# A change to a kernel

A Trainium2 kernel in raw Bass. Each change is traced through the code before it is run; then its result is given, and at the end why.

## The inputs

From the reference program:

~~~python
D_MODEL = 1024
BATCH = 1
SEQ = 512
DEPTH = 1
CHUNK = 64
HEAD_DIM = 64
SWA_Q_HEADS = 8
SWA_KV_HEADS = 2
SWA_WINDOW = 128
WINDOW_CHUNKS = SWA_WINDOW // CHUNK
SWA_BLOCK = 128
FOX_HEADS = 4
SB_HEADS = 4
ATTN_BLOCK = 128
MIX_HEADS = SWA_Q_HEADS + FOX_HEADS + SB_HEADS
MIX_WIDTH = MIX_HEADS * HEAD_DIM
A_Q = SWA_Q_HEADS * HEAD_DIM
A_KV = SWA_KV_HEADS * HEAD_DIM
B_W = FOX_HEADS * HEAD_DIM
C_W = SB_HEADS * HEAD_DIM
IN_SPLITS = (A_Q, A_KV, A_KV, B_W, B_W, B_W, FOX_HEADS, C_W, C_W, C_W)
IN_WIDTH = A_Q + 2 * A_KV + 3 * B_W + FOX_HEADS + 3 * C_W
N_EXPERTS = 32
TOP_K = 4
D_EXPERT = D_MODEL
SWIGLU_LIMIT = 7.0
SWIGLU_ALPHA = 1.702
EXPERT_BLOCK = 256
EPS = 1e-5
kernel_name = "hybrid_chunk_causal_swa_fox_stickbreak_moe"
_drawn_inputs = setup_inputs
def setup_inputs(seed: int = 0) -> dict:
    key = jax.random.key(seed)
    ks = jax.random.split(key, 20)
    nrm = lambda k, shape, s: jax.random.normal(k, shape, jnp.float32) * s
    d = D_MODEL
    return {
        "x": nrm(ks[0], (BATCH, SEQ, d), 1.0),
        "c": nrm(ks[1], (BATCH, d), 1.0),
        "norm1_gain": 1.0 + nrm(ks[2], (DEPTH, d), 0.05),
        "norm2_gain": 1.0 + nrm(ks[3], (DEPTH, d), 0.05),
        "ada_w": nrm(ks[4], (DEPTH, d, 6 * d), 0.5 * d ** -0.5),
        "ada_b": nrm(ks[5], (DEPTH, 6 * d), 0.02),
        "w_in": nrm(ks[6], (DEPTH, d, IN_WIDTH), d ** -0.5),
        "attn_sinks": nrm(ks[7], (DEPTH, SWA_Q_HEADS), 1.0),
        "forget_bias": 1.0 + nrm(ks[8], (DEPTH, FOX_HEADS), 0.5),
        "mix_out_gain": 1.0 + nrm(ks[9], (DEPTH, MIX_WIDTH), 0.05),
        "w_out": nrm(ks[10], (DEPTH, MIX_WIDTH, d), MIX_WIDTH ** -0.5),
        "router_w": nrm(ks[11], (DEPTH, d, N_EXPERTS), d ** -0.5),
        "router_b": nrm(ks[12], (DEPTH, N_EXPERTS), 0.01),
        "expert_w_gate_up": nrm(ks[13], (DEPTH, N_EXPERTS, d, 2 * D_EXPERT), d ** -0.5),
        "expert_b_gate_up": nrm(ks[14], (DEPTH, N_EXPERTS, 2 * D_EXPERT), 0.02),
        "expert_w_down": nrm(ks[15], (DEPTH, N_EXPERTS, D_EXPERT, d), D_EXPERT ** -0.5),
        "expert_b_down": nrm(ks[16], (DEPTH, N_EXPERTS, d), 0.02),
        "final_gain": 1.0 + nrm(ks[17], (d,), 0.05),
    }
def setup_inputs(seed=0):
    import zlib
    import numpy as np
    out = dict(_drawn_inputs(seed))
    spreads = {}
    factors = {'attn_sinks': 64.0,
     'mix_out_gain': 2.738,
     'router_b': 12.698,
     'expert_b_gate_up': 8.0,
     'expert_b_down': 21.518}
    for name, (base, spread) in spreads.items():
        noise = np.random.default_rng([zlib.crc32(name.encode()), seed]).standard_normal(out[name].shape)
        drawn = base * np.exp(spread * noise) if base else spread * noise
        out[name] = __import__('jax').numpy.asarray(drawn.astype(out[name].dtype))
    for name, factor in factors.items():
        out[name] = (out[name] * factor).astype(out[name].dtype)
    return out
~~~

## The kernel

This version passes the check below. Parts that the changes do not touch are left out, as marked.

~~~python
from contextlib import ExitStack
import concourse.bass as bass
from concourse import mybir
F32 = mybir.dt.float32
F32R = mybir.dt.float32r
I32 = mybir.dt.int32
U32 = mybir.dt.uint32
ALU = mybir.AluOpType
ACT = mybir.ActivationFunctionType
AX = mybir.AxisListType
P = 128
SEQ, D = 512, 1024
NT, NK = SEQ // P, D // P
HD = 64
CW = 512
SWA_Q, SWA_KV, FOX, SB = 8, 2, 4, 4
HEADS = SWA_Q + FOX + SB
NE, TOPK = 32, 4
MAX_PASSES = NE + (SEQ * TOPK - NE) // P
NP_TAB = MAX_PASSES + 1
AB = 3
LIMIT, ALPHA, EPS = 7.0, 1.702, 1e-5
NEG = -1e30
QSCALE = HD ** -0.5
SLOTS = 6
KQ = 2
SPLITS = 8
GU_CHUNKS, DN_CHUNKS = 2 * D // CW, D // CW
CHUNKS = GU_CHUNKS + DN_CHUNKS
UPC = NK // KQ
UNITS = CHUNKS * UPC
POOL_Q = 1
USEMS = 8
UTURNS = UNITS // USEMS
LEAD = 2
C_QA, C_KA, C_VA = 0, 512, 640
C_QF, C_KF, C_VF, C_FL = 768, 1024, 1280, 1536
C_QS, C_KS, C_VS = 1540, 1796, 2052
KB = 1024
def build_program(nc, x, c, norm1_gain, norm2_gain, ada_w, ada_b, w_in, attn_sinks, forget_bias,
                  mix_out_gain, w_out, router_w, router_b, w_gu, b_gu, w_dn, b_dn, final_gain, out):
    ctx = ExitStack()
    with ctx:
        base = (nc.sbuf_base + 31) // 32 * 32
        def at(name, shape, dt, offset):
            return nc.alloc_sbuf_tensor_at(name, shape, dt, offset=base + offset)
        ring = at("ring", [P, SLOTS, NK, CW], F32, 0)
        cursor = [96 * KB]
        def small(name, shape, dt):
            size = 4
            for s in shape[1:]:
                size *= s
            t = at(name, shape, dt, cursor[0])
            cursor[0] += (size + 31) // 32 * 32
            return t
        ident = small("ident", [P, P], F32)
        ones = small("ones", [P, P], F32)
        tok_id = small("tok_id", [P, NT], F32)
        slot_iota = small("slot_iota", [P, P], F32)
        expert_of_row = small("expert_of_row", [P, P], F32)
        dest = small("dest", [P, NT, NE], F32)
# ... lines 62 to 64 left out
        iota_e = small("iota_e", [P, NE], F32)
        ybase = small("ybase", [P, NP_TAB], F32)
        ybase_i = small("ybase_i", [P, NP_TAB], I32)
        passes_i = small("passes_i", [P, 1], I32)
        my_slot = small("my_slot", [P, NT, TOPK], F32)
        my_slot_i = small("my_slot_i", [P, NT, TOPK], I32)
        gate = small("gate", [P, NT, TOPK], F32)
# ... lines 72 to 76 left out
        R1, R2, R3, R4 = R0 + 16 * KB, R0 + 32 * KB, R0 + 48 * KB, R0 + 86 * KB
        x_in = at("x_in", [P, NT, D], F32, R0)
        o = at("o", [P, NT, D], F32, R0)
        h2_row = at("h2_row", [P, NT, D], F32, R0)
# ... lines 81 to 87 left out
        h2T = at("h2T", [P, NK, SEQ], F32, R2)
# ... lines 89 to 99 left out
        resid = at("resid", [P, NT, D], F32, R3 + 16 * KB)
# ... lines 101 to 130 left out
        rw = at("rw", [P, NK, NE], F32, R3 + 32 * KB)
# ... lines 132 to 137 left out
        mask = at("mask", [P, NT, NE], F32, R3 + 36 * KB + 128)
        gates_e = at("gates_e", [P, NT, NE], F32, R3 + 36 * KB + 640)
        gsum = at("gsum", [P, NT, 2], F32, R3 + 37 * KB + 128)
        rest = R4
        hot_w = at("hot_w", [P, NT, TOPK, NE], F32, rest)
        count = at("count", [P, NE], F32, rest + 2 * KB)
        nblk = at("nblk", [P, 2, NE], F32, rest + 2 * KB + 128)
# ... lines 145 to 147 left out
        from_pass = at("from_pass", [P, NE], F32, rest + 2 * KB + 768)
        pcmp = at("pcmp", [P, NP_TAB, NE], F32, rest + 3 * KB + 256)
        gT = at("gT", [NE, NT, P], F32, rest + 9 * KB + 256)
        bdn = at("bdn", [NE, D], F32, rest + 12 * KB)
        mixt = at("mixt", [P, CW], F32, rest + 16 * KB)
        m = [R0]
        def moe(name, shape, dt):
            size = 4
            for s in shape[1:]:
                size *= s
            t = at(name, shape, dt, m[0])
            m[0] += size
            return t
        w_hi = moe("w_hi", [P, SPLITS, KQ, CW], F32R)
        w_lo = moe("w_lo", [P, SPLITS, KQ, CW], F32R)
        xT_hi = moe("xT_hi", [P, NK, P], F32R)
        xT_lo = moe("xT_lo", [P, NK, P], F32R)
        aT_hi = moe("aT_hi", [P, NK, P], F32R)
        aT_lo = moe("aT_lo", [P, NK, P], F32R)
        bgu = at("bgu", [P, CW], F32, m[0])
        glu = moe("glu", [P, 2, CW // 2], F32)
        lin = moe("lin", [P, 2, CW // 2], F32)
        sig = moe("sig", [P, 2, CW // 2], F32)
        prod = moe("prod", [P, 2, CW // 2], F32)
        act_out = moe("act_out", [P, 2, CW // 2], F32)
        y_row = moe("y_row", [P, D], F32)
        x_rows = moe("x_rows", [P, D], F32)
        bgu_hi = moe("bgu_hi", [P, CW], F32R)
        bgu_lo = moe("bgu_lo", [P, CW], F32R)
        pick = moe("pick", [P, NT, P], F32)
        ids = moe("ids", [P, 8], I32)
        warm = moe("warm", [P, 8], F32)
        pass_slots = moe("pass_slots", [P, P], F32)
        pick_e = moe("pick_e", [P, P], F32R)
        assert base + m[0] <= nc.sbuf_usable_end, (base + m[0], nc.sbuf_usable_end)
# ... lines 183 to 188 left out
        bank = [ctx.enter_context(nc.psum_tensor(f"bank{i}", [P, 512], F32)) for i in range(8)]
        y_dram = nc.dram_tensor("y_slots", [SEQ * TOPK + P, D], F32, kind="Internal").ap()
        h2_dram = nc.dram_tensor("h2_rows", [SEQ, D], F32, kind="Internal").ap()
        res_dram = nc.dram_tensor("residual", [NT, P, D], F32, kind="Internal").ap()
        mod_dram = nc.dram_tensor("mod_row_dram", [1, 4 * D], F32, kind="Internal").ap()
        def sem(name):
            return ctx.enter_context(nc.semaphore(name))
        ring_loaded = [sem(f"ring_loaded{i}") for i in range(SLOTS)]
        (consts, c_in, x_got, gain_got, mod1_bias, small_got, late_got, x_again, bdn_got, bgu_got) = (sem(n) for n in (
            "consts", "c_in", "x_got", "gain_got", "mod1_bias", "small_got", "late_got", "x_again", "bdn_got", "bgu_got"))
        dve_chain, act_chain = sem("dve_chain"), sem("act_chain")
# ... lines 200 to 211 left out
        hss_ready, hstd_ready, o_norm, ot_done, ot_read = (sem(n) for n in ("hss_ready", "hstd_ready", "o_norm", "ot_done", "ot_read"))
        mix_done, mix_read, x2_ready = sem("mix_done"), sem("mix_read"), sem("x2_ready")
        h2_ready, h2t_done, h2t_read, h2_stored = (sem(n) for n in ("h2_ready", "h2t_done", "h2t_read", "h2_stored"))
        router_done, gate_z, gate_e, gates_ready, mask_ready, rank_done, tables_ready = (sem(n) for n in (
            "router_done", "gate_z", "gate_e", "gates_ready", "mask_ready", "rank_done", "tables_ready"))
        gt_done, gt_read, gb_done, gb_read, resid_ready, res_stored, bgu_ready = (sem(n) for n in (
            "gt_done", "gt_read", "gb_done", "gb_read", "resid_ready", "res_stored", "bgu_ready"))
        split_hi = [sem(f"split_hi{i}") for i in range(USEMS)]
        split_lo = [sem(f"split_lo{i}") for i in range(USEMS)]
        unit_used = [sem(f"unit_used{i}") for i in range(USEMS)]
        pick_step, pick_ready, pick_e_ready = sem("pick_step"), sem("pick_ready"), sem("pick_e_ready")
        ids_done, ids_ready, x_rows_got, xt_done, xt_hi_ready, xt_lo_ready = (sem(n) for n in (
            "ids_done", "ids_ready", "x_rows_got", "xt_done", "xt_hi_ready", "xt_lo_ready"))
# ... lines 225 to 242 left out
        PROJ = [(0, "T", t * P, qaT[:, t, :], QSCALE) for t in range(4)]
# ... lines 244 to 259 left out
        def ada_chunk(i):
            return [(0, CW, ada_v[:, :, i * CW:(i + 1) * CW])]
        STREAM = [(ada_chunk(i), ada_done, i + 1) for i in range(4)]
# ... lines 263 to 286 left out
        def slot_of(ch):
            return (G0 + ch) % SLOTS
        ADA_STEPS = [(m, k) for m in range(len(ada2_chunk)) for k in range(NK)]
        PER_JOB = -(-len(ADA_STEPS) // (len(PROJ) - 1))
        def ada_chunks_over(j):
            return min((j + 1) * PER_JOB, len(ADA_STEPS)) // NK
        load0 = [loads[slot_of(ch)] + 1 for ch in range(CHUNKS)]
        def expert_chunk(e, ch):
            src, n = (w_gu, ch) if ch < GU_CHUNKS else (w_dn, ch - GU_CHUNKS)
            return src[0, bass.ds(e, 1)].rearrange("a (k p) n -> p (a k) n", p=P)[:, :, n * CW:(n + 1) * CW]
        ATT = [("swa", ch, 0) for ch in range(SEQ // HD)]
# ... lines 298 to 301 left out
        NU = len(ATT)
        N_CONST = 19
        def turns(eng, p):
            return [eng.snap(p * UTURNS + (i + 1)) for i in range(UTURNS + 1)]
# ... lines 306 to 337 left out
        def _(pool):
# ... lines 339 to 369 left out
                   allow_small_or_imprecise_dtypes=True).then_inc(consts, 1)
            g.iota(iota_p[:], [[1, NP_TAB]], base=0, channel_multiplier=0,
                   allow_small_or_imprecise_dtypes=True).then_inc(consts, 1)
            pool.wait_ge(tables_ready, 1)
            n_passes = pool.value_load(passes_i[0:1, 0:1], min_val=NE, max_val=MAX_PASSES)
            def fetch_tokens():
                g.indirect_dma_start(
                    out=x_rows[:], out_offset=None, in_=h2_dram, in_offset=bass.IndirectOffsetOnAxis(ap=ids[:, 0:1], axis=0),
                    bounds_check=SEQ - 1, oob_is_err=True).then_inc(x_rows_got, 16)
            def split_low(j):
                ch, q = divmod(j, UPC)
                g.tensor_tensor(w_lo[:, j % SPLITS], ring[:, slot_of(ch), KQ * q:KQ * q + KQ, :],
                                w_hi[:, j % SPLITS].bitcast(F32), ALU.subtract).then_inc(split_lo[j % USEMS], 1)
            pool.wait_ge(h2_stored, 16 * NT)
            pool.wait_ge(ids_ready, 1)
            fetch_tokens()
            for ch in range(LEAD):
                pool.wait_ge(split_hi[ch * UPC + POOL_Q], 1)
                split_low(ch * UPC + POOL_Q)
            with pool.Fori(0, n_passes) as p:
                p1, p2 = pool.snap(p + 1), pool.snap(p + 2)
                nth = [pool.snap(p * GU_CHUNKS + (ch + 1)) for ch in range(GU_CHUNKS)]
                turn = turns(pool, p)
# ... lines 393 to 417 left out
        def _(sc):
            a = nc.scalar
            chain = [0]
            def link(ins):
                chain[0] += 1
                ins.then_inc(act_chain, 1)
                sc.wait_ge(act_chain, chain[0])
# ... lines 425 to 461 left out
            def transposed(u):
                kind, n, _ = ATT[u]
                rows = HD if (kind, n) == ("swa", 0) else P
                cols = SEQ if kind == "swa" else (n + 1) * P
                sc.wait_ge(pt_done, u + 1)
                if u >= AB:
                    sc.wait_ge(pv_done, u - AB + 1)
                a.copy(probT[0:rows, u % AB, 0:cols], bank[3 + u % 2][0:rows, 0:cols]).then_inc(pt_read, 1)
            def outputs(u):
                kind, n, h = ATT[u]
                if kind == "swa" and n % 2 == 1:
                    sc.wait_ge(pv_done, u + 1)
                    a.copy(o[:, n // 2, 0:512], bank[5 + (n // 2) % 2][:]).then_inc(o_read_a, 1)
                if kind == "sb" and h == SB - 1:
                    sc.wait_ge(pv_done, u + 1)
                    a.copy(o[:, n, 768:1024], bank[7 - n % 2][:, 0:256]).then_inc(o_read_a, 1)
# ... lines 478 to 512 left out
            sc.dma_start(head_gain[:], mix_out_gain.rearrange("a (k p) -> p (a k)", p=P), allow_slow_non_contiguous=True).then_inc(late_got, 16)
            sc.dma_start(gain2[:], norm2_gain.broadcast_to([P, D])).then_inc(late_got, 16)
            sc.dma_start(resid[:], xv).then_inc(x_again, 16)
            sc.wait_ge(hss_ready, NT)
            a.activation(hss[:], hss[:], ACT.Sqrt).then_inc(hstd_ready, 1)
            def h2_out(n):
                sc.wait_ge(h2_ready, n + 1)
                sc.dma_start(h2_dram[n * P:(n + 1) * P, :], h2_row[:, n]).then_inc(h2_stored, 16)
                for half in range(2):
                    sc.wait_ge(h2t_done, 2 * n + half + 1)
                    a.copy(h2T[:, 4 * half:4 * half + 4, n * P:(n + 1) * P],
                           bank[4 + 2 * (n % 2) + half][:].rearrange("p (k t) -> p k t", k=4)).then_inc(h2t_read, 1)
# ... lines 525 to 531 left out
                if n >= 1:
                    h2_out(n - 1)
            h2_out(NT - 1)
            sc.dma_start(bdn[:], b_dn[0]).then_inc(bdn_got, 16)
            sc.wait_ge(gate_z, 1)
            a.activation(gate[:], gate[:], ACT.Exp).then_inc(gate_e, 1)
            sc.wait_ge(resid_ready, 2 * NT)
            sc.dma_start(res_dram.rearrange("n p d -> p n d"), resid[:]).then_inc(res_stored, 16)
            sc.wait_ge(h2_stored, 16 * NT)
            sc.wait_ge(res_stored, 16)
            for n in range(4):
                sc.dma_start(bgu[32 * n:32 * n + 32, :], b_gu[0, :, n * CW:(n + 1) * CW]).then_inc(bgu_got, 16)
            def split_high(j):
                ch, q = divmod(j, UPC)
                a.copy(w_hi[:, j % SPLITS], ring[:, slot_of(ch), KQ * q:KQ * q + KQ, :]).then_inc(split_hi[j % USEMS], 1)
            def tokens_high(value):
                sc.wait_ge(xt_done, value)
                a.copy(xT_hi[:, 0:4], bank[6][:].rearrange("p (k t) -> p k t", k=4))
                a.copy(xT_hi[:, 4:8], bank[7][:].rearrange("p (k t) -> p k t", k=4)).then_inc(xt_hi_ready, 1)
            def act_high(ch, p1, p2):
                sc.wait_ge(at_done[ch], p2 if ch >= 2 else p1)
                half = bank[4 + ch % 2][:, 0:256].rearrange("p (k t) -> p k t", k=2)
                a.copy(aT_hi[:, 2 * ch:2 * ch + 2], half).then_inc(at_hi_ready[ch], 1)
            n_passes = sc.value_load(passes_i[0:1, 0:1], min_val=NE, max_val=MAX_PASSES)
            sc.sem_inc(y_stored, 16)
            for hf in range(DN_CHUNKS):
                sc.sem_inc(y_ready[hf], 1)
            for j in range(LEAD * UPC):
                if j % UPC == 0:
                    sc.wait_ge(ring_loaded[slot_of(j // UPC)], 16 * load0[j // UPC])
                split_high(j)
            a.activation(warm[:], ident[:, 0:8], ACT.Sigmoid)
            tokens_high(1)
            with sc.Fori(0, n_passes) as p:
                p1, p2 = sc.snap(p + 1), sc.snap(p + 2)
                nth = [sc.snap(p * GU_CHUNKS + (ch + 1)) for ch in range(GU_CHUNKS)]
                turn = turns(sc, p)
# ... lines 569 to 618 left out
        def _(ve):
            v = nc.vector
            chain = [0]
            def link(ins):
                chain[0] += 1
                ins.then_inc(dve_chain, 1)
                ve.wait_ge(dve_chain, chain[0])
            def wide(ap, n, m):
                return ap.unsqueeze(2).broadcast_to([P, n, m])
# ... lines 628 to 671 left out
            def ada_row(m):
                ve.wait_ge(sum_done, m + 1)
                ve.wait_ge(bias_got[m % 2], 16 * (m // 2 + 1))
                v.tensor_tensor(mod_row[:, m % 2], bank[2 + m % 2][0:1, :], mod_row[:, m % 2], ALU.add).then_inc(row_ready, 1)
# ... lines 676 to 707 left out
            def swa_normalize(u):
                n, b = ATT[u][1], u % AB
                first = HD if n == 0 else 0
                ve.wait_ge(exp_ready, 5 * (u + 1))
                link(v.tensor_tensor(lrow[:, n, :], lrow[:, n, :], sinkd[:, n, :], ALU.add))
                link(v.reciprocal(lrow[:, n, :], lrow[:, n, :]))
                if u >= AB:
                    ve.wait_ge(pt_done, u - AB + 1)
                v.tensor_tensor(prob[:, b].rearrange("p (t j) -> p t j", t=4)[:, :, first:],
                                soft[:, b].rearrange("p (t j) -> p t j", t=4)[:, :, first:],
                                wide(lrow[:, n, :], 4, P - first), ALU.mult).then_inc(swa_ready, 1)
            def fox_outputs(u):
                kind, n, h = ATT[u]
                if kind == "fox" and h == FOX - 1:
                    ve.wait_ge(pv_done, u + 1)
                    link(v.reciprocal(lfox[:, n, :], lfox[:, n, :]))
                    v.tensor_tensor(o[:, n, 512:768].rearrange("p (h d) -> p h d", h=FOX),
                                    bank[7 - n % 2][:, 0:256].rearrange("p (h d) -> p h d", h=FOX),
                                    wide(lfox[:, n, :], FOX, HD), ALU.mult).then_inc(o_read_v, 1)
# ... lines 727 to 798 left out
                link(v.reciprocal(rstd[:, n:n + 1], rstd[:, n:n + 1]))
                link(v.scalar_tensor_tensor(h2_row[:, n], resid[:, n], rstd[:, n:n + 1], scale2, ALU.mult, ALU.mult))
                v.tensor_tensor(h2_row[:, n], h2_row[:, n], shift2, ALU.add).then_inc(h2_ready, 1)
            ve.wait_ge(router_done, 1)
            link(v.tensor_tensor(logit[:], bank[0][:, 0:NT * NE].rearrange("p (n e) -> p n e", n=NT),
                                 rb[:].unsqueeze(1).broadcast_to([P, NT, NE]), ALU.add))
            for n in range(NT):
# ... lines 806 to 830 left out
                                 bank[1][:, 0:NT * NE].rearrange("p (n e) -> p n e", n=NT), ALU.add))
            link(v.scalar_tensor_tensor(dest[:], dest[:], 1.0, mask[:], ALU.add, ALU.mult))
            link(v.tensor_scalar(dest[:], dest[:], -1.0, None, ALU.add))
            for n in range(NT):
                link(v.tensor_tensor(hot_w[:, n], hot[:, n], dest[:, n, :].unsqueeze(1).broadcast_to([P, TOPK, NE]), ALU.mult))
            link(v.tensor_reduce(my_slot[:], hot_w[:], AX.X, ALU.add))
            link(v.tensor_copy(my_slot_i[:], my_slot[:]))
            link(v.tensor_tensor(pcmp[:], pend[:].unsqueeze(1).broadcast_to([P, NP_TAB, NE]), wide(iota_p[:], NP_TAB, NE), ALU.is_le))
            link(v.tensor_reduce(etab[:], pcmp[:], AX.X, ALU.add))
            link(v.tensor_scalar(etab[:], etab[:], float(NE - 1), None, ALU.min))
# ... lines 841 to 845 left out
            link(v.scalar_tensor_tensor(ybase[:], iota_p[:], float(P), ybase[:], ALU.mult, ALU.add))
            link(v.tensor_copy(ybase_i[:], ybase[:]))
            v.tensor_copy(passes_i[:], pend[:, NE - 1:NE]).then_inc(tables_ready, 1)
            ve.wait_ge(gt_done, 1)
            v.tensor_copy(gT[:].rearrange("e n t -> e (n t)"), bank[3][0:NE, :]).then_inc(gt_read, 1)
            for n in range(NT):
                for half in range(2):
                    i = 2 * n + half
                    cs = slice(half * CW, (half + 1) * CW)
                    ve.wait_ge(gb_done, i + 1)
                    if i >= 1:
                        ve.wait_ge(resid_ready, i)
                    v.tensor_tensor(mixt[:], bank[4 + i % 4][:], gate2[:, cs], ALU.mult).then_inc(gb_read, 1)
                    ve.wait_ge(gb_read, i + 1)
                    v.tensor_tensor(resid[:, n, cs], resid[:, n, cs], mixt[:], ALU.add).then_inc(resid_ready, 1)
            def split_low(j):
                ch, q = divmod(j, UPC)
                v.tensor_tensor(w_lo[:, j % SPLITS], ring[:, slot_of(ch), KQ * q:KQ * q + KQ, :],
                                w_hi[:, j % SPLITS].bitcast(F32), ALU.subtract).then_inc(split_lo[j % USEMS], 1)
            def make_pick(dest_col):
                v.tensor_tensor(pick[:], pass_slots[:].unsqueeze(1).broadcast_to([P, NT, P]),
                                dest_col.broadcast_to([P, NT, P]), ALU.is_equal).then_inc(pick_ready, 1)
            def token_ids(value):
                ve.wait_ge(ids_done, value)
                v.tensor_copy(ids[:, 0:1], bank[7][:, 0:1]).then_inc(ids_ready, 1)
            def tokens_low(value):
                ve.wait_ge(xt_hi_ready, value)
                for half in range(2):
                    low = v.tensor_tensor(xT_lo[:, 4 * half:4 * half + 4], bank[6 + half][:].rearrange("p (k t) -> p k t", k=4),
                                          xT_hi[:, 4 * half:4 * half + 4].bitcast(F32), ALU.subtract)
                low.then_inc(xt_lo_ready, 1)
            def act_low(ch, p1):
                ve.wait_ge(at_hi_ready[ch], p1)
                half = bank[4 + ch % 2][:, 0:256].rearrange("p (k t) -> p k t", k=2)
                v.tensor_tensor(aT_lo[:, 2 * ch:2 * ch + 2], half, aT_hi[:, 2 * ch:2 * ch + 2].bitcast(F32),
                                ALU.subtract).then_inc(at_lo_ready[ch], 1)
# ... lines 882 to 887 left out
                ve.sem_inc(unit_used[i], 1)
            for ch in (2, 3):
                ve.sem_inc(at_lo_ready[ch], 1)
            ve.wait_ge(bgu_got, 64)
            odd = bgu[:].rearrange("p (f two) -> p f two", two=2)[:, :, 1]
            link(v.tensor_scalar(odd, odd, 1.0, None, ALU.add))
            link(v.tensor_copy(bgu_hi[:], bgu[:]))
            v.tensor_tensor(bgu_lo[:], bgu[:], bgu_hi[:].bitcast(F32), ALU.subtract).then_inc(bgu_ready, 1)
            ve.wait_ge(bgu_ready, 1)
            link(v.tensor_copy(pass_slots[:], slot_iota[:]))
            make_pick(dest[:, :, 0:1])
            token_ids(1)
            v.tensor_scalar(pick_e[:], expert_of_row[:], 0.0, None, ALU.is_equal).then_inc(pick_e_ready, 1)
            for j in range(LEAD * UPC):
                if j % UPC != POOL_Q:
                    ve.wait_ge(split_hi[j], 1)
                    split_low(j)
            tokens_low(1)
            with ve.Fori(0, n_passes) as p:
                p1, p2 = ve.snap(p + 1), ve.snap(p + 2)
                turn = turns(ve, p)
# ... lines 909 to 956 left out
        def _(pe):
            t = nc.tensor
            def ada(g, i):
                pe.wait_ge(ring_loaded[g % SLOTS], ring_value[g])
                for k in range(NK):
                    mm = t.matmul(bank[i % 2][:], c_rep[:, k, :], ring[:, g % SLOTS, k, :], start=(k == 0), stop=(k == NK - 1))
                mm.then_inc(ada_done, 1)
# ... lines 964 to 979 left out
            def ada_sum(m):
                pe.wait_ge(acc_ready, m + 1)
                if m >= 2:
                    pe.wait_ge(row_ready, m - 1)
                t.matmul(bank[2 + m % 2][0:1, :], ones[:, 0:1], ada_acc[:, m % 2], start=True, stop=True).then_inc(sum_done, 1)
# ... lines 985 to 1109 left out
                        kk = 4 * half + k
                        mm = t.transpose(bank[4 + 2 * (n % 2) + half][:, k * P:(k + 1) * P], o[:, n, kk * P:(kk + 1) * P], ident[:])
                    mm.then_inc(ot_done, 1)
            for n in range(NT):
                pe.wait_ge(ot_read, 2 * n + 2)
                for half in range(2):
                    g, i = OUT0 + half, 2 * n + half
                    pe.wait_ge(ring_loaded[g % SLOTS], ring_value[g])
# ... lines 1118 to 1120 left out
                        mm = t.matmul(bank[i % 4][:], oT[:, k, n * P:(n + 1) * P], ring[:, g % SLOTS, k, :],
                                      start=(k == 0), stop=(k == NK - 1))
                    mm.then_inc(mix_done, 1)
            pe.wait_ge(ot_read, 2 * NT)
            for n in range(NT):
                pe.wait_ge(h2_ready, n + 1)
                for half in range(2):
                    if n >= 2:
                        pe.wait_ge(h2t_read, 2 * (n - 2) + half + 1)
                    for k in range(4):
                        kk = 4 * half + k
                        mm = t.transpose(bank[4 + 2 * (n % 2) + half][:, k * P:(k + 1) * P], h2_row[:, n, kk * P:(kk + 1) * P], ident[:])
                    mm.then_inc(h2t_done, 1)
            pe.wait_ge(mix_read, 2 * NT)
            pe.wait_ge(h2t_read, 2 * NT)
            for n in range(NT):
                for k in range(NK):
                    mm = t.matmul(bank[0][:, n * NE:(n + 1) * NE], h2T[:, k, n * P:(n + 1) * P], rw[:, k, :],
                                  start=(k == 0), stop=(k == NK - 1))
            mm.then_inc(router_done, 1)
            pe.wait_ge(mask_ready, 1)
            for n in range(NT):
                for j in range(n + 1):
                    t.matmul(bank[1][:, n * NE:(n + 1) * NE], ones[:] if j < n else tri_strict[:], mask[:, j, :],
                             start=(j == 0), stop=(j == n))
            for n in range(NT):
                mm = t.matmul(bank[2][:, 0:NE], ones[:], mask[:, n, :], start=(n == 0), stop=(n == NT - 1))
            mm.then_inc(rank_done, 1)
            pe.wait_ge(gates_ready, 1)
            for n in range(NT):
                mm = t.transpose(bank[3][0:NE, n * P:(n + 1) * P], gates_e[:, n, :], ident[:])
            mm.then_inc(gt_done, 1)
            pe.wait_ge(gt_read, 1)
            pe.wait_ge(bdn_got, 16)
            for n in range(NT):
                for half in range(2):
                    i = 2 * n + half
                    if i >= 4:
                        pe.wait_ge(gb_read, i - 3)
                    t.matmul(bank[4 + i % 4][:], gT[:, n, :], bdn[:, half * CW:(half + 1) * CW], start=True, stop=True).then_inc(gb_done, 1)
            pe.wait_ge(gb_read, 2 * NT)
            def token_numbers():
                for n in range(NT):
                    mm = t.matmul(bank[7][:, 0:1], pick[:, n, :], tok_id[:, n:n + 1], start=(n == 0), stop=(n == NT - 1))
                mm.then_inc(ids_done, 1)
            def transpose_tokens():
                for k in range(NK):
                    mm = t.transpose(bank[6 + k // 4][:, (k % 4) * P:(k % 4 + 1) * P], x_rows[:, k * P:(k + 1) * P], ident[:])
                mm.then_inc(xt_done, 1)
            def unit(dst, hi, lo, j, turn, first):
                pe.wait_ge(split_lo[j % USEMS], turn[j // USEMS])
                ch, q = divmod(j, UPC)
                for kk in range(KQ):
                    k = KQ * q + kk
                    w1, w2 = w_hi[:, j % SPLITS, kk, :], w_lo[:, j % SPLITS, kk, :]
                    t.matmul(dst[:], hi[:, k, :], w1, start=(first and k == 0), stop=False)
                    t.matmul(dst[:], hi[:, k, :], w2, start=False, stop=False)
                    mm = t.matmul(dst[:], lo[:, k, :], w1, start=False, stop=(k == NK - 1))
                mm.then_inc(unit_used[j % USEMS], 1)
            def act_transpose(ch, value):
                pe.wait_ge(act_ready[ch], value)
                pe.wait_ge(at_lo_ready[(ch + 2) % 4], pass_value[0])
                for m in range(2):
                    mm = t.transpose(bank[4 + ch % 2][:, m * P:(m + 1) * P],
                                     act_out[:, ch % 2, m * P:(m + 1) * P], ident[:])
                mm.then_inc(at_done[ch], 1)
            n_passes = pe.value_load(passes_i[0:1, 0:1], min_val=NE, max_val=MAX_PASSES)
            for ch in (2, 3):
                pe.sem_inc(at_done[ch], 1)
            pe.wait_ge(pick_ready, 1)
            token_numbers()
            pe.wait_ge(ids_ready, 1)
            pe.wait_ge(x_rows_got, 16)
            transpose_tokens()
            pe.wait_ge(bgu_ready, 1)
            pass_value = [None]
            with pe.Fori(0, n_passes) as p:
                p1, p2 = pe.snap(p + 1), pe.snap(p + 2)
                turn = turns(pe, p)
# ... lines 1200 to 1203 left out
                for ch in range(GU_CHUNKS):
# ... lines 1205 to 1208 left out
                    t.matmul(dst[:], pick_e[rows, :], bgu_lo[rows, :], start=False, stop=False)
                    for q in range(UPC):
                        unit(dst, xT_hi, xT_lo, ch * UPC + q, turn, False)
                        if ch >= 1 and q == 1:
                            act_transpose(ch - 1, p2 if ch - 1 >= 2 else p1)
                        if ch == 0 and q == 3:
                            pe.wait_ge(pick_ready, p2)
# ... lines 1216 to 1228 left out
_INS = ['x', 'c', 'norm1_gain', 'norm2_gain', 'ada_w', 'ada_b', 'w_in', 'attn_sinks', 'forget_bias', 'mix_out_gain',
        'w_out', 'router_w', 'router_b', 'expert_w_gate_up', 'expert_b_gate_up', 'expert_w_down', 'expert_b_down',
        'final_gain']
def kernel(**inputs):
# ... lines 1233 to 1238 left out
    for name in _INS:
        a = _np.ascontiguousarray(inputs[name])
        arrays[f"in_{name}_dram"] = a
        args.append(nc.dram_tensor(f"in_{name}_dram", a.shape, _mybir.dt.from_np(a.dtype), kind="ExternalInput").ap())
    args.append(nc.dram_tensor("out_0_dram", (1, SEQ, D), _mybir.dt.float32, kind="ExternalOutput").ap())
# ... lines 1244 to 1247 left out
~~~

## The check

Each version is built for the chip and then run in the instruction-level simulator with its race detector on. The run must end, and the outputs must be finite and agree with the reference within bounds. A version can fail by a data race, a semaphore race, a deadlock, NaN or inf, wrong values, a read of memory that it has not written, or a refusal by the build. The simulator fills memory that was never written with NaN and refuses most reads of bytes that still belong to an earlier tile.

## Change 1, to the kernel above

~~~diff
--- before.py
+++ after.py
@@ -65,6 +65,7 @@
         iota_e = small("iota_e", [P, NE], F32)
         ybase = small("ybase", [P, NP_TAB], F32)
         ybase_i = small("ybase_i", [P, NP_TAB], I32)
+        warm = small("warm", [P, 8], F32)
         passes_i = small("passes_i", [P, 1], I32)
         my_slot = small("my_slot", [P, NT, TOPK], F32)
         my_slot_i = small("my_slot_i", [P, NT, TOPK], I32)
@@ -138,7 +139,7 @@
         mask = at("mask", [P, NT, NE], F32, R3 + 36 * KB + 128)
         gates_e = at("gates_e", [P, NT, NE], F32, R3 + 36 * KB + 640)
         gsum = at("gsum", [P, NT, 2], F32, R3 + 37 * KB + 128)
-        rest = R4
+        rest = R2
         hot_w = at("hot_w", [P, NT, TOPK, NE], F32, rest)
         count = at("count", [P, NE], F32, rest + 2 * KB)
         nblk = at("nblk", [P, 2, NE], F32, rest + 2 * KB + 128)
@@ -148,8 +149,9 @@
         from_pass = at("from_pass", [P, NE], F32, rest + 2 * KB + 768)
         pcmp = at("pcmp", [P, NP_TAB, NE], F32, rest + 3 * KB + 256)
         gT = at("gT", [NE, NT, P], F32, rest + 9 * KB + 256)
-        bdn = at("bdn", [NE, D], F32, rest + 12 * KB)
-        mixt = at("mixt", [P, CW], F32, rest + 16 * KB)
+        bdn = at("bdn", [NE, D], F32, R1 + 8 * KB)
+        bgu = at("bgu", [P, CW], F32, R1 + 12 * KB)
+        mixt = at("mixt", [P, CW], F32, R1 + 14 * KB)
         m = [R0]
         def moe(name, shape, dt):
             size = 4
@@ -160,23 +162,22 @@
             return t
         w_hi = moe("w_hi", [P, SPLITS, KQ, CW], F32R)
         w_lo = moe("w_lo", [P, SPLITS, KQ, CW], F32R)
-        xT_hi = moe("xT_hi", [P, NK, P], F32R)
-        xT_lo = moe("xT_lo", [P, NK, P], F32R)
         aT_hi = moe("aT_hi", [P, NK, P], F32R)
         aT_lo = moe("aT_lo", [P, NK, P], F32R)
-        bgu = at("bgu", [P, CW], F32, m[0])
         glu = moe("glu", [P, 2, CW // 2], F32)
         lin = moe("lin", [P, 2, CW // 2], F32)
         sig = moe("sig", [P, 2, CW // 2], F32)
         prod = moe("prod", [P, 2, CW // 2], F32)
         act_out = moe("act_out", [P, 2, CW // 2], F32)
         y_row = moe("y_row", [P, D], F32)
+        assert m[0] == R4, (m[0], R4)
         x_rows = moe("x_rows", [P, D], F32)
+        xT_hi = moe("xT_hi", [P, NK, P], F32R)
+        xT_lo = moe("xT_lo", [P, NK, P], F32R)
         bgu_hi = moe("bgu_hi", [P, CW], F32R)
         bgu_lo = moe("bgu_lo", [P, CW], F32R)
         pick = moe("pick", [P, NT, P], F32)
         ids = moe("ids", [P, 8], I32)
-        warm = moe("warm", [P, 8], F32)
         pass_slots = moe("pass_slots", [P, P], F32)
         pick_e = moe("pick_e", [P, P], F32R)
         assert base + m[0] <= nc.sbuf_usable_end, (base + m[0], nc.sbuf_usable_end)
@@ -214,6 +215,7 @@
         h2_ready, h2t_done, h2t_read, h2_stored = (sem(n) for n in ("h2_ready", "h2t_done", "h2t_read", "h2_stored"))
         router_done, gate_z, gate_e, gates_ready, mask_ready, rank_done, tables_ready = (sem(n) for n in (
             "router_done", "gate_z", "gate_e", "gates_ready", "mask_ready", "rank_done", "tables_ready"))
+        bdn_ready = sem("bdn_ready")
         gt_done, gt_read, gb_done, gb_read, resid_ready, res_stored, bgu_ready = (sem(n) for n in (
             "gt_done", "gt_read", "gb_done", "gb_read", "resid_ready", "res_stored", "bgu_ready"))
         split_hi = [sem(f"split_hi{i}") for i in range(USEMS)]
@@ -370,8 +372,6 @@
                    allow_small_or_imprecise_dtypes=True).then_inc(consts, 1)
             g.iota(iota_p[:], [[1, NP_TAB]], base=0, channel_multiplier=0,
                    allow_small_or_imprecise_dtypes=True).then_inc(consts, 1)
-            pool.wait_ge(tables_ready, 1)
-            n_passes = pool.value_load(passes_i[0:1, 0:1], min_val=NE, max_val=MAX_PASSES)
             def fetch_tokens():
                 g.indirect_dma_start(
                     out=x_rows[:], out_offset=None, in_=h2_dram, in_offset=bass.IndirectOffsetOnAxis(ap=ids[:, 0:1], axis=0),
@@ -386,6 +386,8 @@
             for ch in range(LEAD):
                 pool.wait_ge(split_hi[ch * UPC + POOL_Q], 1)
                 split_low(ch * UPC + POOL_Q)
+            pool.wait_ge(tables_ready, 1)
+            n_passes = pool.value_load(passes_i[0:1, 0:1], min_val=NE, max_val=MAX_PASSES)
             with pool.Fori(0, n_passes) as p:
                 p1, p2 = pool.snap(p + 1), pool.snap(p + 2)
                 nth = [pool.snap(p * GU_CHUNKS + (ch + 1)) for ch in range(GU_CHUNKS)]
@@ -513,6 +515,9 @@
             sc.dma_start(head_gain[:], mix_out_gain.rearrange("a (k p) -> p (a k)", p=P), allow_slow_non_contiguous=True).then_inc(late_got, 16)
             sc.dma_start(gain2[:], norm2_gain.broadcast_to([P, D])).then_inc(late_got, 16)
             sc.dma_start(resid[:], xv).then_inc(x_again, 16)
+            sc.dma_start(bdn[:], b_dn[0]).then_inc(bdn_got, 16)
+            for n in range(4):
+                sc.dma_start(bgu[32 * n:32 * n + 32, :], b_gu[0, :, n * CW:(n + 1) * CW]).then_inc(bgu_got, 16)
             sc.wait_ge(hss_ready, NT)
             a.activation(hss[:], hss[:], ACT.Sqrt).then_inc(hstd_ready, 1)
             def h2_out(n):
@@ -532,15 +537,9 @@
                 if n >= 1:
                     h2_out(n - 1)
             h2_out(NT - 1)
-            sc.dma_start(bdn[:], b_dn[0]).then_inc(bdn_got, 16)
             sc.wait_ge(gate_z, 1)
             a.activation(gate[:], gate[:], ACT.Exp).then_inc(gate_e, 1)
-            sc.wait_ge(resid_ready, 2 * NT)
-            sc.dma_start(res_dram.rearrange("n p d -> p n d"), resid[:]).then_inc(res_stored, 16)
-            sc.wait_ge(h2_stored, 16 * NT)
-            sc.wait_ge(res_stored, 16)
-            for n in range(4):
-                sc.dma_start(bgu[32 * n:32 * n + 32, :], b_gu[0, :, n * CW:(n + 1) * CW]).then_inc(bgu_got, 16)
+            a.activation(warm[:], ident[:, 0:8], ACT.Sigmoid)
             def split_high(j):
                 ch, q = divmod(j, UPC)
                 a.copy(w_hi[:, j % SPLITS], ring[:, slot_of(ch), KQ * q:KQ * q + KQ, :]).then_inc(split_hi[j % USEMS], 1)
@@ -552,16 +551,22 @@
                 sc.wait_ge(at_done[ch], p2 if ch >= 2 else p1)
                 half = bank[4 + ch % 2][:, 0:256].rearrange("p (k t) -> p k t", k=2)
                 a.copy(aT_hi[:, 2 * ch:2 * ch + 2], half).then_inc(at_hi_ready[ch], 1)
-            n_passes = sc.value_load(passes_i[0:1, 0:1], min_val=NE, max_val=MAX_PASSES)
             sc.sem_inc(y_stored, 16)
             for hf in range(DN_CHUNKS):
                 sc.sem_inc(y_ready[hf], 1)
-            for j in range(LEAD * UPC):
-                if j % UPC == 0:
-                    sc.wait_ge(ring_loaded[slot_of(j // UPC)], 16 * load0[j // UPC])
+            sc.wait_ge(h2_stored, 16 * NT)
+            sc.wait_ge(router_done, 1)
+            sc.wait_ge(ring_loaded[slot_of(0)], 16 * load0[0])
+            for j in range(UPC):
                 split_high(j)
-            a.activation(warm[:], ident[:, 0:8], ACT.Sigmoid)
             tokens_high(1)
+            sc.wait_ge(resid_ready, 2 * NT)
+            sc.wait_ge(bgu_ready, 1)
+            sc.dma_start(res_dram.rearrange("n p d -> p n d"), resid[:]).then_inc(res_stored, 16)
+            sc.wait_ge(ring_loaded[slot_of(1)], 16 * load0[1])
+            for j in range(UPC, LEAD * UPC):
+                split_high(j)
+            n_passes = sc.value_load(passes_i[0:1, 0:1], min_val=NE, max_val=MAX_PASSES)
             with sc.Fori(0, n_passes) as p:
                 p1, p2 = sc.snap(p + 1), sc.snap(p + 2)
                 nth = [sc.snap(p * GU_CHUNKS + (ch + 1)) for ch in range(GU_CHUNKS)]
@@ -799,6 +804,19 @@
                 link(v.reciprocal(rstd[:, n:n + 1], rstd[:, n:n + 1]))
                 link(v.scalar_tensor_tensor(h2_row[:, n], resid[:, n], rstd[:, n:n + 1], scale2, ALU.mult, ALU.mult))
                 v.tensor_tensor(h2_row[:, n], h2_row[:, n], shift2, ALU.add).then_inc(h2_ready, 1)
+            def make_pick(dest_col):
+                v.tensor_tensor(pick[:], pass_slots[:].unsqueeze(1).broadcast_to([P, NT, P]),
+                                dest_col.broadcast_to([P, NT, P]), ALU.is_equal).then_inc(pick_ready, 1)
+            def token_ids(value):
+                ve.wait_ge(ids_done, value)
+                v.tensor_copy(ids[:, 0:1], bank[7][:, 0:1]).then_inc(ids_ready, 1)
+            ve.wait_ge(bgu_got, 64)
+            odd = bgu[:].rearrange("p (f two) -> p f two", two=2)[:, :, 1]
+            link(v.tensor_scalar(odd, odd, 1.0, None, ALU.add))
+            link(v.tensor_copy(bgu_hi[:], bgu[:]))
+            v.tensor_tensor(bgu_lo[:], bgu[:], bgu_hi[:].bitcast(F32), ALU.subtract).then_inc(bgu_ready, 1)
+            ve.wait_ge(bdn_got, 16)
+            v.tensor_tensor(bdn[:], bdn[:], gate2[0:NE, :], ALU.mult).then_inc(bdn_ready, 1)
             ve.wait_ge(router_done, 1)
             link(v.tensor_tensor(logit[:], bank[0][:, 0:NT * NE].rearrange("p (n e) -> p n e", n=NT),
                                  rb[:].unsqueeze(1).broadcast_to([P, NT, NE]), ALU.add))
@@ -831,9 +849,12 @@
                                  bank[1][:, 0:NT * NE].rearrange("p (n e) -> p n e", n=NT), ALU.add))
             link(v.scalar_tensor_tensor(dest[:], dest[:], 1.0, mask[:], ALU.add, ALU.mult))
             link(v.tensor_scalar(dest[:], dest[:], -1.0, None, ALU.add))
+            link(v.tensor_copy(pass_slots[:], slot_iota[:]))
+            make_pick(dest[:, :, 0:1])
             for n in range(NT):
                 link(v.tensor_tensor(hot_w[:, n], hot[:, n], dest[:, n, :].unsqueeze(1).broadcast_to([P, TOPK, NE]), ALU.mult))
             link(v.tensor_reduce(my_slot[:], hot_w[:], AX.X, ALU.add))
+            token_ids(1)
             link(v.tensor_copy(my_slot_i[:], my_slot[:]))
             link(v.tensor_tensor(pcmp[:], pend[:].unsqueeze(1).broadcast_to([P, NP_TAB, NE]), wide(iota_p[:], NP_TAB, NE), ALU.is_le))
             link(v.tensor_reduce(etab[:], pcmp[:], AX.X, ALU.add))
@@ -853,21 +874,11 @@
                     i = 2 * n + half
                     cs = slice(half * CW, (half + 1) * CW)
                     ve.wait_ge(gb_done, i + 1)
-                    if i >= 1:
-                        ve.wait_ge(resid_ready, i)
-                    v.tensor_tensor(mixt[:], bank[4 + i % 4][:], gate2[:, cs], ALU.mult).then_inc(gb_read, 1)
-                    ve.wait_ge(gb_read, i + 1)
-                    v.tensor_tensor(resid[:, n, cs], resid[:, n, cs], mixt[:], ALU.add).then_inc(resid_ready, 1)
+                    v.tensor_tensor(resid[:, n, cs], resid[:, n, cs], bank[(4, 5, 0, 1)[i % 4]][:], ALU.add).then_inc(resid_ready, 1)
             def split_low(j):
                 ch, q = divmod(j, UPC)
                 v.tensor_tensor(w_lo[:, j % SPLITS], ring[:, slot_of(ch), KQ * q:KQ * q + KQ, :],
                                 w_hi[:, j % SPLITS].bitcast(F32), ALU.subtract).then_inc(split_lo[j % USEMS], 1)
-            def make_pick(dest_col):
-                v.tensor_tensor(pick[:], pass_slots[:].unsqueeze(1).broadcast_to([P, NT, P]),
-                                dest_col.broadcast_to([P, NT, P]), ALU.is_equal).then_inc(pick_ready, 1)
-            def token_ids(value):
-                ve.wait_ge(ids_done, value)
-                v.tensor_copy(ids[:, 0:1], bank[7][:, 0:1]).then_inc(ids_ready, 1)
             def tokens_low(value):
                 ve.wait_ge(xt_hi_ready, value)
                 for half in range(2):
@@ -888,21 +899,12 @@
                 ve.sem_inc(unit_used[i], 1)
             for ch in (2, 3):
                 ve.sem_inc(at_lo_ready[ch], 1)
-            ve.wait_ge(bgu_got, 64)
-            odd = bgu[:].rearrange("p (f two) -> p f two", two=2)[:, :, 1]
-            link(v.tensor_scalar(odd, odd, 1.0, None, ALU.add))
-            link(v.tensor_copy(bgu_hi[:], bgu[:]))
-            v.tensor_tensor(bgu_lo[:], bgu[:], bgu_hi[:].bitcast(F32), ALU.subtract).then_inc(bgu_ready, 1)
-            ve.wait_ge(bgu_ready, 1)
-            link(v.tensor_copy(pass_slots[:], slot_iota[:]))
-            make_pick(dest[:, :, 0:1])
-            token_ids(1)
             v.tensor_scalar(pick_e[:], expert_of_row[:], 0.0, None, ALU.is_equal).then_inc(pick_e_ready, 1)
+            tokens_low(1)
             for j in range(LEAD * UPC):
                 if j % UPC != POOL_Q:
                     ve.wait_ge(split_hi[j], 1)
                     split_low(j)
-            tokens_low(1)
             with ve.Fori(0, n_passes) as p:
                 p1, p2 = ve.snap(p + 1), ve.snap(p + 2)
                 turn = turns(ve, p)
@@ -1110,8 +1112,26 @@
                         kk = 4 * half + k
                         mm = t.transpose(bank[4 + 2 * (n % 2) + half][:, k * P:(k + 1) * P], o[:, n, kk * P:(kk + 1) * P], ident[:])
                     mm.then_inc(ot_done, 1)
-            for n in range(NT):
-                pe.wait_ge(ot_read, 2 * n + 2)
+            def h2_transposed(n):
+                pe.wait_ge(h2_ready, n + 1)
+                for half in range(2):
+                    if n >= 2:
+                        pe.wait_ge(h2t_read, 2 * (n - 2) + half + 1)
+                    for k in range(4):
+                        kk = 4 * half + k
+                        mm = t.transpose(bank[4 + 2 * (n % 2) + half][:, k * P:(k + 1) * P], h2_row[:, n, kk * P:(kk + 1) * P], ident[:])
+                    mm.then_inc(h2t_done, 1)
+            def router(n):
+                pe.wait_ge(h2t_read, 2 * n + 2)
+                if n == 0:
+                    pe.wait_ge(mix_read, 2 * NT - 3)
+                for k in range(NK):
+                    mm = t.matmul(bank[0][:, n * NE:(n + 1) * NE], h2T[:, k, n * P:(n + 1) * P], rw[:, k, :],
+                                  start=(k == 0), stop=(k == NK - 1))
+                if n == NT - 1:
+                    mm.then_inc(router_done, 1)
+            for n in range(NT):
+                pe.wait_ge(ot_read, 2 * n + 2 if n < NT - 1 else 2 * NT)
                 for half in range(2):
                     g, i = OUT0 + half, 2 * n + half
                     pe.wait_ge(ring_loaded[g % SLOTS], ring_value[g])
@@ -1121,26 +1141,16 @@
                         mm = t.matmul(bank[i % 4][:], oT[:, k, n * P:(n + 1) * P], ring[:, g % SLOTS, k, :],
                                       start=(k == 0), stop=(k == NK - 1))
                     mm.then_inc(mix_done, 1)
-            pe.wait_ge(ot_read, 2 * NT)
-            for n in range(NT):
-                pe.wait_ge(h2_ready, n + 1)
-                for half in range(2):
-                    if n >= 2:
-                        pe.wait_ge(h2t_read, 2 * (n - 2) + half + 1)
-                    for k in range(4):
-                        kk = 4 * half + k
-                        mm = t.transpose(bank[4 + 2 * (n % 2) + half][:, k * P:(k + 1) * P], h2_row[:, n, kk * P:(kk + 1) * P], ident[:])
-                    mm.then_inc(h2t_done, 1)
-            pe.wait_ge(mix_read, 2 * NT)
-            pe.wait_ge(h2t_read, 2 * NT)
-            for n in range(NT):
-                for k in range(NK):
-                    mm = t.matmul(bank[0][:, n * NE:(n + 1) * NE], h2T[:, k, n * P:(n + 1) * P], rw[:, k, :],
-                                  start=(k == 0), stop=(k == NK - 1))
-            mm.then_inc(router_done, 1)
+            for n in range(NT):
+                h2_transposed(n)
+                if n >= 1:
+                    router(n - 1)
+            router(NT - 1)
             pe.wait_ge(mask_ready, 1)
             for n in range(NT):
                 for j in range(n + 1):
+                    if n == 0:
+                        pe.wait_ge(mix_read, 2 * NT)
                     t.matmul(bank[1][:, n * NE:(n + 1) * NE], ones[:] if j < n else tri_strict[:], mask[:, j, :],
                              start=(j == 0), stop=(j == n))
             for n in range(NT):
@@ -1150,15 +1160,6 @@
             for n in range(NT):
                 mm = t.transpose(bank[3][0:NE, n * P:(n + 1) * P], gates_e[:, n, :], ident[:])
             mm.then_inc(gt_done, 1)
-            pe.wait_ge(gt_read, 1)
-            pe.wait_ge(bdn_got, 16)
-            for n in range(NT):
-                for half in range(2):
-                    i = 2 * n + half
-                    if i >= 4:
-                        pe.wait_ge(gb_read, i - 3)
-                    t.matmul(bank[4 + i % 4][:], gT[:, n, :], bdn[:, half * CW:(half + 1) * CW], start=True, stop=True).then_inc(gb_done, 1)
-            pe.wait_ge(gb_read, 2 * NT)
             def token_numbers():
                 for n in range(NT):
                     mm = t.matmul(bank[7][:, 0:1], pick[:, n, :], tok_id[:, n:n + 1], start=(n == 0), stop=(n == NT - 1))
@@ -1184,7 +1185,6 @@
                     mm = t.transpose(bank[4 + ch % 2][:, m * P:(m + 1) * P],
                                      act_out[:, ch % 2, m * P:(m + 1) * P], ident[:])
                 mm.then_inc(at_done[ch], 1)
-            n_passes = pe.value_load(passes_i[0:1, 0:1], min_val=NE, max_val=MAX_PASSES)
             for ch in (2, 3):
                 pe.sem_inc(at_done[ch], 1)
             pe.wait_ge(pick_ready, 1)
@@ -1193,6 +1193,16 @@
             pe.wait_ge(x_rows_got, 16)
             transpose_tokens()
             pe.wait_ge(bgu_ready, 1)
+            pe.wait_ge(gt_read, 1)
+            pe.wait_ge(bdn_ready, 1)
+            for n in range(NT):
+                for half in range(2):
+                    i = 2 * n + half
+                    if i >= 4:
+                        pe.wait_ge(resid_ready, i - 3)
+                    t.matmul(bank[(4, 5, 0, 1)[i % 4]][:], gT[:, n, :], bdn[:, half * CW:(half + 1) * CW], start=True, stop=True).then_inc(gb_done, 1)
+            pe.wait_ge(resid_ready, 2 * NT)
+            n_passes = pe.value_load(passes_i[0:1, 0:1], min_val=NE, max_val=MAX_PASSES)
             pass_value = [None]
             with pe.Fori(0, n_passes) as p:
                 p1, p2 = pe.snap(p + 1), pe.snap(p + 2)
@@ -1209,7 +1219,7 @@
                     t.matmul(dst[:], pick_e[rows, :], bgu_lo[rows, :], start=False, stop=False)
                     for q in range(UPC):
                         unit(dst, xT_hi, xT_lo, ch * UPC + q, turn, False)
-                        if ch >= 1 and q == 1:
+                        if ch >= 1 and q == 2:
                             act_transpose(ch - 1, p2 if ch - 1 >= 2 else p1)
                         if ch == 0 and q == 3:
                             pe.wait_ge(pick_ready, p2)
~~~

### Trace

1. Hunks in order.
- `warm` becomes a small tensor.
- `rest` goes from R4 to R2, so `hot_w`, `count`, `nblk`, `from_pass`, `pcmp` and `gT` move; `bdn`, `bgu` and `mixt` move into R1+8..16 KB.
- The moe list is reordered: `xT_hi`/`xT_lo` go after `x_rows`.
- `bdn_ready` is added.
- Pool: `wait_ge(tables_ready, 1)` moves behind the two prologue `split_low` calls.
- ACT: bdn/bgu loads are earlier; `split_high` for units 0–3 runs before `resid_ready`; the residual store is later and its `res_stored` wait is gone.
- DVE: bgu split, gate2 scaling of bdn, pick and token ids all come earlier; the bias add reads PSUM directly.
- PE: router is interleaved with the h2 transposes; bias matmuls use banks 4, 5, 0, 1 after the token transposes; `act_transpose` moves from q == 1 to q == 2.

2. Space and the new assert. `w_hi` is 8*2*512*4 = 32 KB (R0+0..32), `w_lo` R0+32..64, `aT_hi` 64..68, `aT_lo` 68..72, five 2 KB buffers 72..82, `y_row` 82..86. That equals R4 = R0+86 KB, so `assert m[0] == R4` holds. Then `x_rows` 86..90, `xT_hi` 90..94, `xT_lo` 94..98, `bgu_hi`/`bgu_lo` 98..102, `pick` 102..104, then ids 32 B, `pass_slots` 512 B, `pick_e` 512 B. The moe sum is 32 bytes smaller, and `small` grew by 32 bytes. The end does not grow if R0 follows the cursor (its line is left out).

3. The relocated routing tables against h2T. h2T is R2..R2+16 KB. Every `rest` tensor lies in R2..R2+11.25 KB. Could DVE overwrite h2T while the router reads it? DVE does `ve.wait_ge(router_done, 1)` before logits, and the increment sits on the last router matmul; TensorE matmuls complete in program order. The printed table writes come after this wait, so h2T is dead by then.

4. The same tables against `w_lo`. `w_lo` starts at R0+32 KB = R2, exactly `rest`. Unit j occupies R2 + 4096*(j % 8), length 2*512*4 = 4096 bytes. Unit 0 is bytes 0..4096, unit 1 is 4096..8192, unit 2 is 8192..12288, unit 3 is 12288..16384, unit 5 is 20480..24576.
`pcmp` starts at 3*1024+256 = 3328. MAX_PASSES = 32 + 2016//128 = 47, NP_TAB = 48, and 48*32*4 = 6144 bytes, so it ends at 9472. Unit 1 lies wholly inside `pcmp`.

5. Who writes unit 1, and when? POOL_Q = 1, UPC = 4, LEAD = 2, so Pool handles j = 1 and j = 5 before its loop. Its lines now read: `pool.wait_ge(h2_stored, 16 * NT)`, `pool.wait_ge(ids_ready, 1)`, `fetch_tokens()`, `pool.wait_ge(split_hi[ch * UPC + POOL_Q], 1)`, `split_low(...)`. `tables_ready` is waited on only after both. Does any of these waits imply that DVE is done with `pcmp`?
- `h2_stored`: four h2 stores, long before `pcmp`.
- `ids_ready`: incremented by `token_ids(1)`, which DVE issues after `my_slot` and before `my_slot_i` and the `pcmp` lines. So it precedes both the `pcmp` write and the `etab` reduction.
- `split_hi[1]`: incremented by ACT's second split_high. ACT reaches it after gate_z, `h2_stored`, `router_done` and `ring_loaded` of chunk 0; none of these needs `pcmp`. `tokens_high(1)` and the `resid_ready` wait come after all four units.

No path leads from `link(v.tensor_reduce(etab[:], pcmp[:], ...))` to Pool's j = 1.

6. Does a reverse path exist, from Pool's split to `pcmp`? After `token_ids(1)`, DVE waits only on its own `dve_chain` through the table lines up to `tables_ready`, as far as printed. It first waits for `gt_done` afterwards. No wait on `split_lo[1]` by DVE is printed there. So the write by Pool of bytes 4096..8192 at R2 and DVE's write and read of `pcmp` are unordered both ways.
In the passing version `rest` was R4, away from `w_lo`, and Pool waited for `tables_ready` first; both protections went together. Pool may overwrite comparisons before they are summed, or DVE may overwrite weights that PE multiplies later. The engines are independent and synchronise through semaphores only.

7. Unit 5 on Pool: R2+20..24 KB, outside the tables; `split_hi[5]` follows ACT's `resid_ready` wait of 2*NT, hence the whole table phase. Units 0, 2, 3 are on DVE after the bias loop; gT (R2+9472..11520) lies in unit 2, and its last read precedes `gb_done` of 8, waited by DVE. Those close.

8. `w_hi` units 0–3 cover R0..R0+16 KB, the h2_row bytes. ACT waits `h2_stored` 64 and `router_done`; PE issues every h2 transpose before its last router matmul, so both readers are finished. Units 4–7 cover R1 with bdn, bgu and mixt; `resid_ready` of 8 and `bgu_ready` precede. The early loads into R1+8..14 KB overlay whatever lines 81–87 put there; those lines are left out.

9. Residual store: `resid` is R0+64..80 KB, overlaid by aT, glu, lin, sig and prod. The old `sc.wait_ge(res_stored, 16)` before the loop is gone, and no replacement is printed. Only the first pass's bodies, left out, could order the store's read before those writes. A possible second conflict, not decided.

10. Could a deadlock come first? DVE makes pick, waits `ids_done`; PE must pass `gates_ready`, whose increment is in lines left out, then transposes gates, sees `pick_ready`, does token numbers. Bank 7 was last filled by h2 transposes, and `router(3)` waits h2t_read of 8. Then PE waits `x_rows_got` (Pool needs only ids_ready), and `gt_read`, which DVE supplies after the tables. For the bias loop `resid_ready` of 1 at i = 4 is produced by DVE from `gb_done`. No cycle in the printed lines. Bank 0's logits and bank 1's ranks are read by DVE before `gt_read`, so the reuse is ordered. `bdn * gate2[0:NE]` scales output columns, so the product keeps its value.

11. Weighing. The Pool/DVE overlap on R2+4096..8192 is unordered on every schedule in the printed lines and is met in the prologue, before any output; the residual store is only possible and later. The forecast is a data race on SBUF between Pool's `w_lo[:, 1]` write and DVE's `pcmp`.

Verdict before the run: it fails with a data race (chance of passing: 4 in 100).

### Result

The version failed with a data race.

~~~text
RaceCondition: Single-core race (core 0)
WRITE(w_lo_143) without proper synchronization with prior op WRITE(pcmp_137) which is DVE instruction #432, but this WRITE is only synchronized with DVE instructions through #430.
Prior Instruction I-2084 : DVE TensorTensor wait:S[dve_chain]>=242 out=[dt.float32@pcmp_137_set:[[1536, 128], [1, 1536]]] in=[dt.float32@pend_133_set:[[32, 128], [0, 48], [1, 32]], dt.float32@iota_p_58_set:[[48, 128], [1, 48], [0, 32]]] op=AluOpType.is_le  update:S[dve_chain]++1
Current Instruction I-383 :  PL TensorTensor wait:S[split_hi1]>=1 out=[dt.float32r@w_lo_143_set+1024:[[8192, 128], [1, 1024]]] in=[dt.float32@ring_49_set+5120:[[24576, 128], [1, 1024]], dt.float32@w_hi_142_set+1024:[[8192, 128], [1, 1024]]] op=AluOpType.subtract  update:S[split_lo1]++1
~~~

## Trying a fix

Step 5 found it: I-383 is Pool's unit 1 at w_lo offset 1024, covering `pcmp` bytes of DVE #432, beyond the synchronised #430. Moving Pool's `tables_ready` wait set it off. Step 9's dropped `res_stored` wait is the same slip; waiting before unit 4 mends it.

~~~diff
--- before.py
+++ after.py
@@ -384,8 +384,8 @@
             pool.wait_ge(ids_ready, 1)
             fetch_tokens()
+            pool.wait_ge(tables_ready, 1)
             for ch in range(LEAD):
                 pool.wait_ge(split_hi[ch * UPC + POOL_Q], 1)
                 split_low(ch * UPC + POOL_Q)
-            pool.wait_ge(tables_ready, 1)
             n_passes = pool.value_load(passes_i[0:1, 0:1], min_val=NE, max_val=MAX_PASSES)
             with pool.Fori(0, n_passes) as p:
@@ -564,4 +564,5 @@
             sc.wait_ge(bgu_ready, 1)
             sc.dma_start(res_dram.rearrange("n p d -> p n d"), resid[:]).then_inc(res_stored, 16)
+            sc.wait_ge(res_stored, 16)
             sc.wait_ge(ring_loaded[slot_of(1)], 16 * load0[1])
             for j in range(UPC, LEAD * UPC):
~~~

`tables_ready` follows the linked table lines, so Pool writes unit 1 after `pcmp` is dead, while `fetch_tokens()` still runs early. The table phase does not wait on Pool's splits, so no cycle appears. DVE's prologue waits for `split_hi[4]`, which now follows the residual store, before its pass writes. No space or count changes. Early loads and writes over buffers placed by left-out lines remain the main risk; a pass is more likely than not. Chance of passing: 70 in 100.

The patched version passed the check.

The pass confirms that ordering Pool's unit 1 after `tables_ready` removes the reported race; the patched version was not run on a chip. This cures the fault and gives up the overlap of Pool's first split with the table phase. "Step 9's dropped `res_stored` wait is the same slip" guesses that left-out lines order nothing there. That hunk was not tested alone, and it holds the splits of units 4 to 7 behind the residual store.

## Why change 1 failed

The rule is in the Trainium skill, "Trainium Architecture — The Big Picture": engines run independently and only semaphores order them. Scratch and `w_lo` may share bytes only if, on those bytes, the last use of one is ordered before the first write of the other. Here the scratch comes first, so its last read must be ordered before Pool's write. Before the change, `rest = R4` kept the bytes apart, and Pool also waited for `tables_ready` first.

On a chip either engine could overwrite the other's bytes, damaging the `etab` counts or the weights' low parts, so a run there is at risk too.

The trace in hindsight. The forecast was right. Steps 4 to 6 decided it.

Step 10 is false in "Pool needs only ids_ready": `fetch_tokens()` also follows `pool.wait_ge(h2_stored, 16 * NT)`, a value of 64. This does not alter its conclusion.

Steps 8, 9 and 10 rested partly on left-out lines. The patched version passed, so nothing in the early loads or the deadlock question stopped it. Step 9's doubt over the residual store is not settled for the failing version: its run stopped at the first race, and the patched version waits for `res_stored` before ACT splits unit 4. That wait removed alone was not run.

To carry over. When a change overlays scratch on bytes that another engine fills later, or moves that engine's wait, compute the overlap per unit and check that the write is still ordered, directly or through other engines, after the scratch's last read.
